# A change to a kernel

A Trainium2 kernel in Tile. Each change is traced through the code before it is run; then its result is given, and at the end why.

## The inputs

From the reference program:

~~~python
D_MODEL = 1024
BATCH = 1
SEQ = 1024
DEPTH = 2
N_MIXERS = 2
GRID_W = 64
EPS = 1e-6
ATT_HEADS = 8
ATT_KV_HEADS = 2
ATT_HEAD_DIM = 128
ATT_GROUP = ATT_HEADS // ATT_KV_HEADS
ATT_Q_BLOCK = 128
ROPE_THETA = 10000.0
ATT_Q_W = ATT_HEADS * ATT_HEAD_DIM
ATT_KV_W = ATT_KV_HEADS * ATT_HEAD_DIM
ATT_IN_W = 2 * ATT_Q_W + 2 * ATT_KV_W
GDN_QK_HEADS = 8
GDN_V_HEADS = 16
GDN_DK = 128
GDN_DV = 128
GDN_CONV = 5
GDN_CHUNK = 64
GDN_QK_W = GDN_QK_HEADS * GDN_DK
GDN_V_W = GDN_V_HEADS * GDN_DV
GDN_CONV_W = 2 * GDN_QK_W + GDN_V_W
GDN_IN_W = GDN_CONV_W + GDN_V_W + 4 * GDN_V_HEADS
D_FF = 2816
FFN_CONV = 3
kernel_name = "hybrid_axial_gqa_gated_deltanet_convffn_encoder"
_drawn_inputs = setup_inputs
def setup_inputs(seed: int = 0) -> dict:
    key = jax.random.key(seed)
    ks = jax.random.split(key, 24)
    n_attn = (DEPTH + N_MIXERS - 1) // N_MIXERS
    n_gdn = DEPTH // N_MIXERS
    f32 = jnp.float32
    def w(k, shape, fan_in):
        return jax.random.normal(k, shape, f32) * (fan_in ** -0.5)
    def gain(k, shape):
        return 1.0 + 0.02 * jax.random.normal(k, shape, f32)
    a_log = jnp.log(jax.random.uniform(ks[12], (n_gdn, 2, GDN_V_HEADS), f32, 1.0, 16.0))
    dt = jnp.exp(jax.random.uniform(ks[13], (n_gdn, 2, GDN_V_HEADS), f32,
                                    float(np.log(1e-3)), float(np.log(1e-1))))
    dt_bias = dt + jnp.log(-jnp.expm1(-dt))
    return {
        "x": jax.random.normal(ks[0], (BATCH, SEQ, D_MODEL), f32),
        "norm_mix": gain(ks[1], (DEPTH, D_MODEL)),
        "norm_ffn": gain(ks[2], (DEPTH, D_MODEL)),
        "norm_final": gain(ks[3], (D_MODEL,)),
        "attn_w_in": w(ks[4], (n_attn, D_MODEL, ATT_IN_W), D_MODEL),
        "attn_q_norm": gain(ks[5], (n_attn, ATT_HEAD_DIM)),
        "attn_k_norm": gain(ks[6], (n_attn, ATT_HEAD_DIM)),
        "attn_w_out": w(ks[7], (n_attn, ATT_Q_W, D_MODEL), ATT_Q_W),
        "gdn_w_in": w(ks[8], (n_gdn, D_MODEL, GDN_IN_W), D_MODEL),
        "gdn_conv_w": w(ks[9], (n_gdn, GDN_CONV, GDN_CONV_W), GDN_CONV),
        "gdn_conv_b": 0.02 * jax.random.normal(ks[10], (n_gdn, GDN_CONV_W), f32),
        "gdn_a_log": a_log,
        "gdn_dt_bias": dt_bias,
        "gdn_o_norm": gain(ks[14], (n_gdn, GDN_DV)),
        "gdn_w_out": w(ks[15], (n_gdn, GDN_V_W, D_MODEL), GDN_V_W),
        "ffn_w_up": w(ks[16], (DEPTH, D_MODEL, 2 * D_FF), D_MODEL),
        "ffn_conv_w": w(ks[17], (DEPTH, FFN_CONV, 2 * D_FF), FFN_CONV),
        "ffn_conv_b": 0.02 * jax.random.normal(ks[18], (DEPTH, 2 * D_FF), f32),
        "ffn_w_down": w(ks[19], (DEPTH, D_FF, D_MODEL), D_FF),
    }
def setup_inputs(seed=0):
    import zlib
    import numpy as np
    out = dict(_drawn_inputs(seed))
    spreads = {}
    factors = {'norm_mix': 3.372,
     'norm_final': 9.017,
     'attn_q_norm': 8.0,
     'attn_k_norm': 8.0,
     'gdn_conv_b': 3.17,
     'gdn_o_norm': 16.215,
     'norm_ffn': 4.991,
     'ffn_conv_b': 5.049}
    for name, (base, spread) in spreads.items():
        noise = np.random.default_rng([zlib.crc32(name.encode()), seed]).standard_normal(out[name].shape)
        drawn = base * np.exp(spread * noise) if base else spread * noise
        out[name] = __import__('jax').numpy.asarray(drawn.astype(out[name].dtype))
    for name, factor in factors.items():
        out[name] = (out[name] * factor).astype(out[name].dtype)
    return out
~~~

## The kernel

This version passes the check below. Parts that the changes do not touch are left out, as marked.

~~~python
# ... lines 1 to 4 stand in the diff
from concourse import mybir
from concourse.bass_utils import run_bass_kernel_spmd
F32 = mybir.dt.float32
F32R = mybir.dt.float32r
F16 = mybir.dt.float16
AF = mybir.ActivationFunctionType
ALU = mybir.AluOpType
AX = mybir.AxisListType
PSUM = bass.MemoryType.PSUM
DRAM = bass.MemoryType.DRAM
P = 128
S = 1024
D = 1024
KT = D // P
NC = S // P
NH = 8
EPS = 1e-6
NFF = 22
FF_GROUPS = (6, 6, 6, 4)
H2 = S // 2
HALVES = (slice(0, H2), slice(H2, S))
Q32 = [slice(32 * i, 32 * i + 32) for i in range(4)]
def flat(t):
    return t.rearrange("p a b -> p (a b)")
class Trunk:
    def __init__(self, ctx, tc, ap):
        self.tc, self.nc, self.ap = tc, tc.nc, ap
        nc = self.nc
        pool = lambda **k: ctx.enter_context(tc.tile_pool(**k))
# ... lines 34 to 40 stand in the diff
        self.power = self.const.tile([P, 16], F32, name="power")
        nc.vector.memset(self.power, -0.5)
        self.gain_mix = self.load("norm_mix", [P, 2, KT])
        self.gain_ffn = self.load("norm_ffn", [P, 2, KT])
        self.gain_final = self.load("norm_final", [P, KT])
    def load(self, name, shape, pool=None, src=None, bufs=None):
        t = (pool or self.const).tile(list(shape), F32, name=name, bufs=bufs)
        self.nc.sync.dma_start(out=t, in_=self.ap[name] if src is None else src)
        return t
    def big(self):
# ... lines 51 to 56 stand in the diff
            setattr(self, n, ctx.enter_context(self.tc.tile_pool(name=n, bufs=b, space=PSUM)))
        return ctx
    def spill(self, name, src, shape=(P, S)):
        t = self.dram.tile(list(shape), F32, name=name)
        self.nc.sync.dma_start(out=t, in_=src)
        return t
# ... lines 63 to 77 stand in the diff
        return out
    def dense(self, acc, w, ys, halves=HALVES):
        n = len(ys)
        one = len(halves) == 1
        for k, ((hi, lo), (yh, yl)) in enumerate(zip(w, ys)):
            for t, (a, y) in enumerate(((hi, yh), (hi, yl), (lo, yh))):
                for hs in halves:
                    self.nc.tensor.matmul(acc if one else acc[:, hs], lhsT=a, rhs=y[:, hs],
                                          start=(k == 0 and t == 0), stop=(k == n - 1 and t == 2))
    def pair(self, pool, tag="y", w=S):
        return (pool.tile([P, w], F32R, name=tag + "h"), pool.tile([P, w], F32R, name=tag + "l"))
    def rstd(self, tot, n, pool, tag="rs"):
        nc = self.nc
        w = tot.shape[-1]
        v, r = (pool.tile([P, w], F32, name=f"{tag}{i}_{w}", bufs=2) for i in range(2))
        nc.vector.tensor_scalar(out=v, in0=tot, scalar1=1.0 / n, scalar2=EPS, op0=ALU.mult, op1=ALU.add)
        nc.gpsimd.tensor_tensor(out=r, in0=v, in1=self.power[:, :w], op=ALU.pow)
        return r
    def lane_sums(self, acc, sq):
        for j in range(sq.shape[-1] // P):
            self.nc.tensor.matmul(acc[:, j:j + 1], lhsT=sq[:, j * P:(j + 1) * P], rhs=self.ones[:, 0:1],
                                  start=True, stop=True)
    def spread(self, r):
        bc = self.bank()
# ... lines 102 to 105 left out
    def norm(self, h, gain, tmp, ys=None, out=None):
        nc = self.nc
        for i, hs in enumerate(HALVES):
            ssq = None
            for k in range(KT):
                sq = tmp.tile([P, H2], F32, name="sq", bufs=3)
# ... lines 112 to 115 left out
            tot = self.bank()
            self.lane_sums(tot, ssq)
            bc = self.spread(self.rstd(tot[:, 0:H2 // P], D, tmp))
            for k in range(KT):
                y = tmp.tile([P, H2], F32, name="sq", bufs=3)
# ... lines 121 to 130 left out
        nc.scalar.copy(out=raw, in_=acc)
# ... lines 132 to 138 left out
    def attention(self):
        nc, tc, ap = self.nc, self.tc, self.ap
        w = ap["attn_in"]
        with ExitStack() as ctx, ExitStack() as kvs, self.banks(sp=4):
            kv = kvs.enter_context(tc.tile_pool(name="kv", bufs=1, side="right"))
            op = ctx.enter_context(tc.tile_pool(name="op", bufs=1))
            tmp = ctx.enter_context(tc.tile_pool(name="tmp", bufs=5))
            o = [op.tile([P, S], F32, name=f"o{h}") for h in range(NH)]
            gains = self.load("attn_gain", [P, 4], kv)
            ks = []
            vh = kv.tile([P, NC, 256], F32R, name="vh")
# ... lines 150 to 156 stand in the diff
                self.cos = self.load("cos", [P, S], rp)
                self.sin = self.load("sin", [P, S], rp)
                ys = [self.pair(yp) for _ in range(KT)]
                self.norm(o, self.gain_mix[:, 0], tmp, ys)
                for j in range(2):
                    acc = self.big()
                    self.dense(acc, self.weights(w[NH + j]), ys)
                    sq = tmp.tile([P, S], F32, name="t")
                    r = self.rope(acc, gains[:, 2:3], gains[:, 3:4], sq, tmp)
                    kp = self.pair(kv, f"k{j}")
                    tot = self.bank()
                    self.lane_sums(tot, sq)
                    rk = self.rstd(tot[:, :NC], P, tmp)
                    for i, hs in enumerate(HALVES):
                        bc = self.spread(rk[:, 4 * i:4 * i + 4])
# ... lines 172 to 178 stand in the diff
                        tok = slice((i + t) * P, (i + t + 1) * P)
                        for k, ((hi, lo), (yh, yl)) in enumerate(zip(wv, ys)):
                            for n, (a, b) in enumerate(((yh, hi), (yl, hi), (yh, lo))):
                                nc.tensor.matmul(acc[:, t * 256:(t + 1) * 256], lhsT=a[:, tok], rhs=b,
                                                 start=(k == 0 and n == 0), stop=(k == KT - 1 and n == 2))
# ... lines 184 to 190 left out
                for h in range(NH):
                    acc = self.big()
                    self.dense(acc, self.weights(w[h]), ys)
                    sq = tmp.tile([P, S], F32, name="t")
                    r = self.rope(acc, gains[:, 0:1], gains[:, 1:2], sq, tmp)
                    tot = self.bank()
# ... lines 197 to 200 left out
            with tc.tile_pool(name="qp", bufs=2) as qp, tc.tile_pool(name="pt", bufs=4) as ptp:
# ... lines 202 to 204 left out
            with tc.tile_pool(name="yp", bufs=KT) as yp:
                ys = [self.pair(yp) for _ in range(KT)]
# ... lines 207 to 211 left out
        for hs in HALVES:
# ... lines 213 to 215 left out
                r = tmp.tile([P, H2], F32, name="res", bufs=2)
                self.nc.sync.dma_start(out=r, in_=res(m)[:, hs])
                self.nc.vector.tensor_tensor(out=self.h[m][:, hs], in0=acc, in1=r, op=ALU.add)
    def heads(self, qd, gd, ks, vh, vl, scale, o, tmp, qp, ptp):
# ... lines 220 to 249 left out
        for g, (h, hs) in enumerate(groups):
# ... lines 251 to 256 left out
            for j in range(NC):
# ... lines 258 to 260 left out
                for i in range(4):
                    nc.tensor.transpose(out=pt[:, i * P:(i + 1) * P], in_=ps[g][i][:, j * P:(j + 1) * P],
                                        identity=self.ident)
# ... lines 264 to 269 left out
    def ffn_layer(self, layer):
        nc, tc, ap = self.nc, self.tc, self.ap
        with tc.tile_pool(name="yp", bufs=KT) as yp, tc.tile_pool(name="gp", bufs=6) as gp, \
                tc.tile_pool(name="tmp", bufs=5) as tmp, self.banks(sp=4):
            cw = self.load("ffn_cw", [P, 2 * NFF, 4], tmp, ap["ffn_cw"][layer], bufs=1)
            ys = [self.pair(yp) for _ in range(KT)]
            self.norm(self.h, self.gain_ffn[:, layer], tmp, ys)
            f0 = 0
            for gi, n in enumerate(FF_GROUPS):
# ... lines 279 to 302 left out
                else:
                    for hs in HALVES:
                        for m in range(KT):
                            acc = self.bank()
                            self.dense(acc, self.weights(w(m)), g, [hs])
                            nc.vector.tensor_tensor(out=self.h[m][:, hs], in0=acc, in1=self.h[m][:, hs], op=ALU.add)
                f0 += n
# ... lines 310 to 335 stand in the diff
            nc.scalar.activation(out=t[0], in_=t[0], func=AF.Exp, scale=-1.0)
            nc.vector.tensor_scalar(out=t[1], in0=t[0], scalar1=1.0, scalar2=None, op0=ALU.add)
            nc.scalar.activation(out=t[2], in_=t[1], func=AF.Ln)
            nc.vector.tensor_scalar(out=t[3], in0=t[1], scalar1=-1.0, scalar2=None, op0=ALU.add)
            nc.vector.tensor_tensor(out=t[0], in0=t[0], in1=t[3], op=ALU.subtract)
            nc.vector.reciprocal(out=t[1], in_=t[1])
            nc.vector.tensor_tensor(out=t[0], in0=t[0], in1=t[1], op=ALU.mult)
            nc.vector.tensor_tensor(out=t[0], in0=t[0], in1=t[2], op=ALU.add)
            sp = gt.tile([P, 2, 2, P], F32, name="sp")
            nc.vector.scalar_tensor_tensor(out=sp.rearrange("p a d m -> p (a d m)"), in0=xf, scalar=0.0, in1=t[0],
# ... lines 346 to 355 stand in the diff
                nc.tensor.matmul(tot[:, d * P:(d + 1) * P], lhsT=self.ones, rhs=g[:, d], start=True, stop=True)
            gc = gt.tile([P, 2, P], F32, name="gc")
            nc.vector.tensor_copy(out=flat(gc), in_=cum[:, :2 * P])
            self.egc, self.negc, self.ebias, self.egl, self.yds = (
                gp.tile([P, 2, P], F32, name=n) for n in ("egc", "negc", "ebias", "egl", "yds"))
# ... lines 361 to 364 left out
            nc.scalar.activation(out=flat(self.egl), in_=tot[:, :2 * P], func=AF.Exp)
            nc.vector.tensor_tensor(out=t[0][:, :2 * P], in0=tot[:, :2 * P], in1=flat(self.ebias), op=ALU.add)
            nc.scalar.activation(out=flat(self.yds), in_=t[0][:, :2 * P], func=AF.Exp)
            rows = self.bank()
            for d in range(2):
# ... lines 370 to 378 stand in the diff
        nc.scalar.activation(out=t, in_=acc, func=AF.Identity, scale=c[:, 2:3], bias=c[:, 5:6])
        for i, sh in ((0, -2), (1, -1), (3, 1), (4, 2)):
            o, a = (t[:, -sh:], acc[:, :S + sh]) if sh < 0 else (t[:, :S - sh], acc[:, sh:])
            nc.vector.scalar_tensor_tensor(out=o, in0=a, scalar=c[:, i:i + 1], in1=o, op0=ALU.mult, op1=ALU.add)
        nc.scalar.activation(out=t, in_=t, func=AF.Silu)
        return t
    def gdn_in(self, j, ys, tmp, dp):
        nc = self.nc
        w, cw = self.ap["gdn_in"], self.cw5
        pk = self.dram.tile([NC, P, 5, P], F32, name=f"pk{j}")
        self.pk.append(pk)
        def proj(i):
            acc = self.big()
            self.dense(acc, self.weights(w[i]), ys)
            return acc
# ... lines 394 to 444 stand in the diff
        return kks, qks
    def gate_rows(self, i, acc, tmp):
        z = tmp.tile([P, S], F32, name="t")
        self.nc.scalar.activation(out=z, in_=acc, func=AF.Silu)
# ... lines 449 to 481 stand in the diff
        self.negoff = self.load("negoff", [P, P], dp)
        self.lvl = self.load("lvl", [P, 2, 3, 32], dp)
        self.cw5 = self.load("gdn_cw", [P, 32, 6], dp)
        self.o_gain = self.load("gdn_gain", [P, 1], dp)
        half = {}
        for n, w in (("mask4", P), ("id32", 32), ("ident", P)):
            t = self.load(n, [P, w], dp) if n != "ident" else self.ident
# ... lines 489 to 499 stand in the diff
        every = lambda t: t.unsqueeze(1).broadcast_to([P, 16, t.shape[-1]])
        mms = lambda acc, l, r: [nc.tensor.matmul(acc[:, m], lhsT=l[:, m], rhs=r[:, m], start=True, stop=True)
                                 for m in range(16)]
        def plus(acc, l, r, base):
            for m in range(16):
# ... lines 505 to 524 stand in the diff
            acc = packed()
            plus(acc, bx, tp, id_all)
            tp = small("tp")
            nc.scalar.copy(out=flat(tp), in_=flat(acc))
        for lv in range(3):
# ... lines 530 to 539 left out
            tp = small("tp")
            nc.scalar.copy(out=flat(tp), in_=flat(acc))
        wk = dp.tile([P, 16, 32], F16, name="wk", bufs=1)
        nc.vector.transpose(out=flat(wk), in_=flat(tp))
        for q in Q32:
# ... lines 545 to 555 stand in the diff
        x64 = dp.tile([P, 16, 64], F16, name="x64", bufs=1)
        for h in range(2):
            ms = range(8 * h, 8 * h + 8)
# ... lines 559 to 565 stand in the diff
                nc.tensor.matmul(acc[b, m % 8], lhsT=w0[b, m, b], rhs=x64[b, m], start=True, stop=True)
# ... lines 567 to 668 stand in the diff
            yp = yps.enter_context(tc.tile_pool(name="yp", bufs=KT))
            ys = [self.pair(yp) for _ in range(KT)]
            xd = [self.spill(f"xd{k}", self.h[k]) for k in range(KT)]
            with tc.tile_pool(name="nt", bufs=1) as nt:
                self.norm(self.h, self.gain_mix[:, 1], nt, ys)
            self.hp.close()
            gp = right.enter_context(tc.tile_pool(name="gp", bufs=1, side="right"))
            self.gates(ys, gp)
# ... lines 677 to 697 stand in the diff
                for m in range(KT):
                    acc = self.big()
                    self.dense(acc, self.weights(ap["gdn_out"][m][:, k0:k1]), os)
                    r = tmp.tile([P, S], F32, name="t")
                    nc.sync.dma_start(out=r, in_=xd[m])
# ... lines 703 to 709 left out
            with tc.tile_pool(name="ot", bufs=2) as ot, self.banks(sp=4):
# ... lines 711 to 723 left out
    def run(self, out, start, stop):
# ... lines 725 to 732 left out
        if stop == 5:
            with tc.tile_pool(name="ft", bufs=1) as ft, self.banks(sp=4):
# ... lines 735 to 766 left out
    a["gdn_in"] = tiles(w[:, :48 * P], KT)
# ... lines 768 to 784 left out
    row, col = r[:, None] % 32, np.arange(32)[None, :]
# ... lines 786 to 797 left out
    col = np.tile(np.arange(64), 16).astype(f)
# ... lines 799 to 817 left out
~~~

## The check

Each version is built for the chip and then run in the instruction-level simulator with its race detector on. The run must end, and the outputs must be finite and agree with the reference within bounds. A version can fail by a data race, a semaphore race, a deadlock, NaN or inf, wrong values, a read of memory that it has not written, or a refusal by the build. The simulator fills memory that was never written with NaN and refuses most reads of bytes that still belong to an earlier tile. Tile gives a tile its slot at its first write; tiles of one tag take their slots in the order in which the code first writes them, while other ready work may be reordered; a deadlock over slots is found when the kernel is built. The race detector takes semaphore waits and drains, with what follows from them, as order. Queue order serves between TensorE's matmuls and transposes, except in the row-tile case below; on another engine it does not order a compute instruction's write after an earlier compute instruction's read, whatever the distance. It also counts as data races, when nothing orders them, two engines on one PSUM bank and 32-partition quadrant, reads included; two matmuls from different row tiles of one tiling mode into one bank and quadrant; and two Pool instructions in which different Q7 cores both read or both write the same 16 partitions, the cores being counted from each operand's start partition. A wait on an engine's compute instruction covers its earlier compute instructions. Most reads of SBUF or PSUM bytes last written under another tensor's name are refused, padding included.

## Change 1, to the kernel above

~~~diff
--- before.py
+++ after.py
@@ -1,4 +1,4 @@
-from contextlib import ExitStack
+from contextlib import ExitStack, contextmanager
 import numpy as np
 import concourse.bass as bass
 import concourse.tile as tile
@@ -34,7 +34,7 @@
         self.const = pool(name="const", bufs=1)
         self.dram = pool(name="dram", bufs=1, space=DRAM)
         self.mm = pool(name="mm", bufs=2, space=PSUM)
-        self.wp = pool(name="wp", bufs=4)
+        self.wp = pool(name="wp", bufs=3)
         self.ones = self.const.tile([P, P], F32, name="ones")
         nc.vector.memset(self.ones, 1.0)
         self.ident = self.load("ident", [P, P])
@@ -51,6 +51,13 @@
         return self.mm.tile([P, S], F32, name="mm")
     def bank(self):
         return self.sp.tile([P, H2], F32, name="sp")
+    @contextmanager
+    def ahead(self, n):
+        tc = self.tc
+        p = tc.cur_priority
+        q = tc.cur_priority = p - n * 100000
+        yield
+        tc.cur_priority = p + tc.cur_priority - q
     def banks(self, **bufs):
         ctx = ExitStack()
         for n, b in bufs.items():
@@ -63,15 +70,14 @@
     def split(self, src, hi, lo):
         self.nc.scalar.copy(out=hi, in_=src)
         self.nc.vector.tensor_tensor(out=lo, in0=src, in1=hi.bitcast(F32), op=ALU.subtract)
-    def weights(self, src):
+    def weights(self, src, pool=None):
         kt, n = src.shape[1], src.shape[2]
         step = H2 // n
         out = []
         for k in range(0, kt, step):
             c = min(step, kt - k)
             raw = self.wp.tile([P, H2], F32, name="w_raw", bufs=2)[:, :c * n]
-            hi = self.wp.tile([P, H2], F32R, name="w_hi")[:, :c * n]
-            lo = self.wp.tile([P, H2], F32R, name="w_lo")[:, :c * n]
+            hi, lo = (t[:, :c * n] for t in self.pair(pool or self.wp, "w", H2))
             self.nc.sync.dma_start(out=raw, in_=src[:, k:k + c].rearrange("p k n -> p (k n)"))
             self.split(raw, hi, lo)
             out += [(hi[:, i * n:(i + 1) * n], lo[:, i * n:(i + 1) * n]) for i in range(c)]
@@ -150,7 +156,8 @@
             vl = kv.tile([P, NC, 256], F32R, name="vl")
             scale = kv.tile([P, NH, NC], F32, name="scale")
             qd, gd = [], []
-            with tc.tile_pool(name="yp", bufs=KT) as yp, tc.tile_pool(name="rp", bufs=1) as rp:
+            with tc.tile_pool(name="yp", bufs=KT) as yp, tc.tile_pool(name="rp", bufs=1) as rp, \
+                    tc.tile_pool(name="wvp", bufs=4) as wvp:
                 for hs in HALVES:
                     for k in range(KT):
                         nc.sync.dma_start(out=o[k][:, hs], in_=ap["xT"][k][:, hs])
@@ -172,7 +179,7 @@
                         nc.vector.tensor_tensor(out=r[:, hs], in0=r[:, hs], in1=bc, op=ALU.mult)
                     self.split(r, *kp)
                     ks.append(kp)
-                wv = self.weights(ap["attn_v"])
+                wv = self.weights(ap["attn_v"], wvp)
                 for i in range(0, NC, 2):
                     acc = self.bank()
                     for t in range(2):
@@ -310,26 +317,26 @@
     def gates(self, ys, gp):
         nc, tc, ap = self.nc, self.tc, self.ap
         with tc.tile_pool(name="gt", bufs=1) as gt:
+            rows = gt.tile([64, S], F32, name="rows")
+            acc = self.big()[:64]
+            self.dense(acc, self.weights(ap["gdn_ab"]), ys)
+            nc.scalar.copy(out=rows, in_=acc)
             acc = self.bank()
-            wab = self.weights(ap["gdn_ab"])
             for n in range(NC):
-                tok = slice(n * P, (n + 1) * P)
-                for k, ((hi, lo), (yh, yl)) in enumerate(zip(wab, ys)):
-                    for t, (a, b) in enumerate(((yh, hi), (yl, hi), (yh, lo))):
-                        nc.tensor.matmul(acc[:, n * 64:(n + 1) * 64], lhsT=a[:, tok], rhs=b,
-                                         start=(k == 0 and t == 0), stop=(k == KT - 1 and t == 2))
-            ab = acc.rearrange("p (n d a h) -> p n d a h", n=NC, d=2, a=2)
+                nc.tensor.transpose(out=acc[:, n * 64:(n + 1) * 64], in_=rows[:, n * P:(n + 1) * P],
+                                    identity=self.ident[:64, :64])
+            ab = acc.rearrange("p (n d a j v) -> p d a j n v", n=NC, d=2, a=2, v=2)
+            heads = lambda t: t.rearrange("p (j n v) -> p j n v", j=8, n=NC)
+            every = lambda t: t.rearrange("p (j v) -> p j v", v=2).unsqueeze(2).broadcast_to([P, 8, NC, 2])
             dtb = self.load("dtb", [P, 2, 16], gt, ap["gdn_dt"].partition_broadcast(P))
             alog = self.load("alog", [P, 2, 16], gt, ap["gdn_alog"].partition_broadcast(P))
             tri = self.load("tri", [P, 2, P], gt)
             nc.scalar.activation(out=alog, in_=alog, func=AF.Exp)
+            nc.vector.tensor_scalar(out=flat(alog), in0=flat(alog), scalar1=-1.0, scalar2=None, op0=ALU.mult)
             x = gt.tile([P, 2, 2, P], F32, name="x")
             for d in range(2):
-                xa = x[:, 0, d].rearrange("p (n h) -> p n h", n=NC)
-                xb = x[:, 1, d].rearrange("p (n h) -> p n h", n=NC)
-                nc.vector.tensor_tensor(out=xa, in0=ab[:, :, d, 0], op=ALU.add,
-                                        in1=dtb[:, d].unsqueeze(1).broadcast_to([P, NC, 16]))
-                nc.vector.tensor_scalar(out=xb, in0=ab[:, :, d, 1], scalar1=-1.0, scalar2=None, op0=ALU.mult)
+                nc.vector.tensor_tensor(out=heads(x[:, 0, d]), in0=ab[:, d, 0], in1=every(dtb[:, d]), op=ALU.add)
+                nc.vector.tensor_scalar(out=heads(x[:, 1, d]), in0=ab[:, d, 1], scalar1=-1.0, scalar2=None, op0=ALU.mult)
             xf = x.rearrange("p a d m -> p (a d m)")
             t = [gt.tile([P, 512], F32, name=f"sp{i}") for i in range(4)]
             nc.vector.scalar_tensor_tensor(out=t[0], in0=xf, scalar=-1.0, in1=xf, op0=ALU.mult, op1=ALU.max)
@@ -346,10 +353,7 @@
                                            op0=ALU.max, op1=ALU.add)
             g = gt.tile([P, 2, P], F32, name="g")
             for d in range(2):
-                nc.vector.scalar_tensor_tensor(
-                    out=g[:, d].rearrange("p (n h) -> p n h", n=NC), scalar=-1.0, op0=ALU.mult, op1=ALU.mult,
-                    in0=sp[:, 0, d].rearrange("p (n h) -> p n h", n=NC),
-                    in1=alog[:, d].unsqueeze(1).broadcast_to([P, NC, 16]))
+                nc.vector.tensor_tensor(out=heads(g[:, d]), in0=heads(sp[:, 0, d]), in1=every(alog[:, d]), op=ALU.mult)
             cum, tot = self.bank(), self.bank()
             for d in range(2):
                 nc.tensor.matmul(cum[:, d * P:(d + 1) * P], lhsT=tri[:, d], rhs=g[:, d], start=True, stop=True)
@@ -370,9 +374,9 @@
                 nc.tensor.transpose(out=rows[:, d * P:(d + 1) * P], in_=gc[:, d], identity=self.ident)
             rs = gt.tile([P, 2, P], F32, name="rs")
             nc.scalar.copy(out=flat(rs), in_=rows[:, :2 * P])
-            self.grow = self.dram.tile([2, 16, NC, P], F32, name="grow")
+            self.grow = self.dram.tile([2, P, P], F32, name="grow")
             for d in range(2):
-                nc.sync.dma_start(out=self.grow[d].rearrange("h n c -> n h c"), in_=rs[:, d])
+                nc.sync.dma_start(out=self.grow[d], in_=rs[:, d])
     def conv5(self, acc, c, tmp):
         nc = self.nc
         t = tmp.tile([P, S], F32, name="t")
@@ -394,51 +398,55 @@
         def put(i, t):
             nc.sync.dma_start(out=pk[:, :, i].rearrange("n p c -> p n c"), in_=t.rearrange("p (n c) -> p n c", n=NC))
         def natural(t, i):
-            pt = self.big()
-            for n in range(NC):
-                nc.tensor.transpose(out=pt[:, n * P:(n + 1) * P], in_=t[:, n * P:(n + 1) * P], identity=self.ident)
-            r = tmp.tile([P, S], F32, name="t")
-            nc.scalar.copy(out=r, in_=pt)
-            put(i, r)
-        kq = []
-        tot = self.bank()
-        for i, c in enumerate((8 + j, j)):
-            t = self.conv5(proj(c), cw[:, c], tmp)
-            sq = tmp.tile([P, S], F32, name="t")
-            nc.scalar.activation(out=sq, in_=t, func=AF.Square)
-            self.lane_sums(tot[:, i * NC:(i + 1) * NC], sq)
-            kq.append(t)
+            for h in range(2):
+                pt = self.bank()
+                for n in range(4):
+                    nc.tensor.transpose(out=pt[:, n * P:(n + 1) * P], in_=t[:, h * H2 + n * P:h * H2 + (n + 1) * P],
+                                        identity=self.ident)
+                r = tmp.tile([P, H2], F32, name="h", bufs=2)
+                nc.scalar.copy(out=r, in_=pt)
+                nc.sync.dma_start(out=pk[4 * h:4 * h + 4, :, i].rearrange("n p c -> p n c"),
+                                  in_=r.rearrange("p (n c) -> p n c", n=4))
+        kq = [self.conv5(proj(c), cw[:, c], tmp) for c in (8 + j, j)]
+        with self.ahead(2):
+            tot = self.bank()
+            for i in range(2):
+                for h, hs in enumerate(HALVES):
+                    sq = tmp.tile([P, H2], F32, name="h", bufs=2)
+                    nc.scalar.activation(out=sq, in_=kq[i][:, hs], func=AF.Square)
+                    self.lane_sums(tot[:, i * NC + 4 * h:i * NC + 4 * h + 4], sq)
+            r = self.rstd(tot[:, :2 * NC], 1, dp)
+            self.rq.append(dp.tile([P, NC, 2], F32, name="rq", bufs=2))
+            nc.vector.tensor_scalar(out=self.rq[j], in0=r[:, NC:].unsqueeze(2).broadcast_to([P, NC, 2]),
+                                    scalar1=float(P) ** -0.5, scalar2=None, op0=ALU.mult)
+            kT, qT = kq
+            rd = self.dram.tile([NC, P], F32, name=f"rd{j}")
+            nc.sync.dma_start(out=rd.rearrange("n p -> p n"), in_=r[:, :NC])
+            for h, hs in enumerate(HALVES):
+                bc = tmp.tile([P, H2], F32, name="h", bufs=2)
+                nc.sync.dma_start(out=bc.rearrange("p (n c) -> p n c", n=4),
+                                  in_=rd[4 * h:4 * h + 4].partition_broadcast(P))
+                nc.vector.tensor_tensor(out=kT[:, hs], in0=kT[:, hs], in1=bc, op=ALU.mult)
+            put(0, kT)
+            put(1, qT)
+            kks, qks = {}, {}
+            for i in (1, 0):
+                kks[i], qks[i] = (dp.tile([P, H2], F32, name=n, bufs=3) for n in ("kks", "qks"))
+                for rhs, dst in ((kT, kks[i]), (qT, qks[i])):
+                    acc = self.bank()
+                    for n in range(4):
+                        tok = slice((4 * i + n) * P, (4 * i + n + 1) * P)
+                        nc.tensor.matmul(acc[:, n * P:(n + 1) * P], lhsT=kT[:, tok], rhs=rhs[:, tok], start=True, stop=True)
+                    if rhs is kT:
+                        chunks = lambda t: t.rearrange("p (n c) -> p n c", n=4)
+                        nc.vector.tensor_tensor(out=chunks(dst), in0=chunks(acc), op=ALU.mult,
+                                                in1=self.negoff.unsqueeze(1).broadcast_to([P, 4, P]))
+                    else:
+                        nc.scalar.copy(out=dst, in_=acc)
         z = lambda e: self.gate_rows(2 * j + e, proj(32 + 2 * j + e), tmp)
         z(0)
-        r = self.rstd(tot[:, :2 * NC], 1, dp)
-        nc.vector.tensor_scalar(out=r[:, NC:], in0=r[:, NC:], scalar1=float(P) ** -0.5, scalar2=None, op0=ALU.mult)
-        pt = self.bank()
-        nc.tensor.transpose(out=pt[:2 * NC, :P], in_=r, identity=self.ident)
-        rr = dp.tile([2 * NC, P], F32, name="rr", bufs=1)
-        nc.vector.tensor_copy(out=rr, in_=pt[:2 * NC, :P])
-        rd = self.spill(f"rd{j}", rr, (2 * NC, P))
-        for i, t in enumerate(kq):
-            bc = tmp.tile([P, S], F32, name="t")
-            nc.sync.dma_start(out=bc.rearrange("p (n c) -> p n c", n=NC),
-                              in_=rd[i * NC:(i + 1) * NC].partition_broadcast(P))
-            nc.vector.tensor_tensor(out=t, in0=t, in1=bc, op=ALU.mult)
-            put(i, t)
-        kT, qT = kq
-        kks = dp.tile([P, S], F32, name="kks", bufs=1)
-        qks = dp.tile([P, S], F32, name="qks", bufs=1)
-        for rhs, dst in ((kT, kks), (qT, qks)):
-            acc = self.big()
-            for n in range(NC):
-                tok = slice(n * P, (n + 1) * P)
-                nc.tensor.matmul(acc[:, tok], lhsT=kT[:, tok], rhs=rhs[:, tok], start=True, stop=True)
-            if dst is kks:
-                nc.vector.tensor_tensor(out=kks.rearrange("p (n c) -> p n c", n=NC), op=ALU.mult,
-                                        in0=acc.rearrange("p (n c) -> p n c", n=NC),
-                                        in1=self.negoff.unsqueeze(1).broadcast_to([P, NC, P]))
-            else:
-                nc.scalar.copy(out=qks, in_=acc)
+        z(1)
         natural(kT, 2)
-        z(1)
         for e in range(2):
             i = 16 + 2 * j + e
             natural(self.conv5(proj(i), cw[:, i], tmp), 3 + e)
@@ -449,33 +457,30 @@
         self.zd[i] = self.spill(f"zd{i}", z)
     def decay(self, j, d, kks, qks, dp):
         nc = self.nc
-        ah = dp.tile([P, 16, P], F16, name="ah", bufs=1)
-        al = dp.tile([P, 16, P], F16, name="al", bufs=1)
-        prs = []
-        for hf in range(2):
-            pr = dp.tile([P, 8, P], F32, name="pr", bufs=3)
+        ah, al, prs = {}, {}, {}
+        for i in (range(4) if d == 0 else range(3, -1, -1)):
+            if i // 2 not in ah:
+                ah[i // 2], al[i // 2] = (dp.tile([P, 8, P], F16, name=n, bufs=3) for n in ("ah", "al"))
+            pr = prs[i] = dp.tile([P, 4, P], F32, name="pr", bufs=6)
+            m0 = 16 * j + 4 * i
+            nc.sync.dma_start(out=pr, in_=self.grow[d, m0:m0 + 4].partition_broadcast(P))
+            for m in range(4):
+                nc.vector.scalar_tensor_tensor(out=pr[:, m], in0=pr[:, m], in1=self.maskneg[:, d],
+                                               scalar=self.ebias[:, d, m0 + m:m0 + m + 1], op0=ALU.add, op1=ALU.add)
+            nc.scalar.activation(out=pr, in_=pr, func=AF.Exp)
             prn = pr.rearrange("p (n v) c -> p n v c", v=2)
-            for v in range(2):
-                nc.sync.dma_start(out=prn[:, :, v], in_=self.grow[d, 2 * j + v, 4 * hf:4 * hf + 4].partition_broadcast(P))
-            for n in range(4):
-                for v in range(2):
-                    m = (4 * hf + n) * 16 + 2 * j + v
-                    nc.vector.scalar_tensor_tensor(out=prn[:, n, v], in0=prn[:, n, v], in1=self.maskneg[:, d],
-                                                   scalar=self.ebias[:, d, m:m + 1], op0=ALU.add, op1=ALU.add)
-            nc.scalar.activation(out=flat(pr), in_=flat(pr), func=AF.Exp)
-            bc = lambda t: (t[:, hf * H2:(hf + 1) * H2].rearrange("p (n c) -> p n c", n=4).unsqueeze(2)
-                            .broadcast_to([P, 4, 2, P]))
-            at = dp.tile([P, 8, P], F32, name="at", bufs=1)
+            bc = lambda t: (t[i // 2][:, (i % 2) * 256:(i % 2) * 256 + 256].rearrange("p (n c) -> p n c", n=2)
+                            .unsqueeze(2).broadcast_to([P, 2, 2, P]))
+            at = dp.tile([P, 4, P], F32, name="at", bufs=1)
             nc.vector.tensor_tensor(out=at.rearrange("p (n v) c -> p n v c", v=2), in0=prn, in1=bc(kks), op=ALU.mult)
             nc.vector.tensor_tensor(out=prn, in0=prn, in1=bc(qks), op=ALU.mult)
-            hs = slice(8 * hf, 8 * hf + 8)
-            nc.scalar.copy(out=ah[:, hs], in_=at)
-            nc.vector.tensor_tensor(out=al[:, hs], in0=at, in1=ah[:, hs], op=ALU.subtract)
-            prs.append(pr)
+            hi, lo = (t[i // 2][:, 4 * (i % 2):4 * (i % 2) + 4] for t in (ah, al))
+            nc.scalar.copy(out=hi, in_=at)
+            nc.vector.tensor_tensor(out=lo, in0=at, in1=hi, op=ALU.subtract)
         return ah, al, prs
     def delta_buffers(self, dp):
         nc = self.nc
-        self.zb = {n: dp.tile([P, 16, P], F16, name=n, bufs=1) for n in ("ax", "bx", "ap", "t0", "w0")}
+        self.zb = {n: dp.tile([P, 16, P], F16, name=n, bufs=1) for n in ("ax", "bx", "t0", "w0")}
         for n in self.zb:
             nc.vector.memset(self.zb[n], 0.0)
         self.maskneg = self.load("maskneg", [P, 2, P], dp)
@@ -489,11 +494,12 @@
             half[n] = dp.tile([P, w], F16, name=n + "_16", bufs=1)
             nc.vector.tensor_copy(out=half[n], in_=t)
         self.mask4, self.id32, self.ident16 = half["mask4"], half["id32"], half["ident"]
-        self.nident16 = dp.tile([P, P], F16, name="nident16", bufs=1)
-        nc.vector.tensor_scalar(out=self.nident16, in0=self.ident, scalar1=-1.0, scalar2=None, op0=ALU.mult)
+        self.nident16, self.twice16 = (dp.tile([P, P], F16, name=n, bufs=1) for n in ("nident16", "twice16"))
+        for t, f in ((self.nident16, -1.0), (self.twice16, 2.0)):
+            nc.vector.tensor_scalar(out=t, in0=self.ident, scalar1=f, scalar2=None, op0=ALU.mult)
     def inverse(self, d, ah, al, dp):
         nc = self.nc
-        ax, bx, apb, t0, w0 = (self.zb[n] for n in ("ax", "bx", "ap", "t0", "w0"))
+        ax, bx, t0, w0 = (self.zb[n] for n in ("ax", "bx", "t0", "w0"))
         up = [(Q32[i], Q32[i + 1]) for i in (0, 2)]
         dn = [(Q32[i + 1], Q32[i]) for i in (0, 2)]
         a, b = (slice(0, 64), slice(64, 128)) if d == 0 else (slice(64, 128), slice(0, 64))
@@ -505,20 +511,18 @@
                 nc.tensor.matmul(acc[:, m], lhsT=l[:, m], rhs=r[:, m], start=(m == 0), stop=False)
             nc.tensor.matmul(flat(acc), lhsT=self.ident16, rhs=base, start=False, stop=True)
         packed = lambda: self.ip.tile([P, 16, 32], F32, name="ip")
-        small = lambda n: dp.tile([P, 16, 32], F16, name=n, bufs=2)
-        for r, c in (dn if d == 0 else up):
-            nc.gpsimd.memset(apb[r, :, c], 0.0)
+        small = lambda n: dp.tile([P, 16, 32], F16, name=n, bufs=2 if n == "tp" else 1)
         for r, c in (up if d == 0 else dn):
             nc.gpsimd.memset(t0[r, :, c], 0.0)
         for r, c in (dn if d == 0 else up) + (up if d == 0 else dn):
             nc.gpsimd.memset(w0[r, :, c], 0.0)
         nc.gpsimd.memset(t0[a, :, b], 0.0)
         nc.gpsimd.memset(w0[b, :, a], 0.0)
-        for q in Q32:
-            nc.vector.tensor_copy(out=ax[q, :, q], in_=ah[q, :, q])
-        for s, c in (up if d == 0 else dn):
-            nc.vector.tensor_copy(out=apb[s, :, c], in_=ah[s, :, c])
-        nc.vector.tensor_tensor(out=bx, in0=ah, in1=every(self.mask4), op=ALU.mult)
+        for h in ah:
+            hs = slice(8 * h, 8 * h + 8)
+            for q in Q32:
+                nc.vector.tensor_copy(out=ax[q, hs, q], in_=ah[h][q, :, q])
+            nc.vector.tensor_tensor(out=bx[:, hs], in0=ah[h], in1=every(self.mask4)[:, hs], op=ALU.mult)
         id_all = every(self.id32)
         tp = id_all
         for k in range(3):
@@ -545,11 +549,16 @@
             nc.vector.tensor_copy(out=w0[q, :, q], in_=wk[q])
             nc.vector.tensor_copy(out=t0[q, :, q], in_=tp[q])
         acc = packed()
-        mms(acc, apb, tp)
         x = small("x")
-        nc.scalar.copy(out=flat(x), in_=flat(acc))
+        for c, r in (dn if d == 0 else up):
+            for m in range(16):
+                nc.tensor.matmul(acc[c, m], lhsT=ah[m // 8][r, m % 8, c], rhs=tp[r, m], start=True, stop=True)
+        for c, r in (dn if d == 0 else up):
+            nc.scalar.copy(out=x[c], in_=acc[c])
         acc = packed()
-        mms(acc, w0, x)
+        for c, r in (dn if d == 0 else up):
+            for m in range(16):
+                nc.tensor.matmul(acc[c, m], lhsT=w0[c, m, c], rhs=x[c, m], start=True, stop=True)
         for r, c in (dn if d == 0 else up):
             nc.scalar.copy(out=t0[r, :, c], in_=acc[r])
             nc.vector.transpose(out=w0[c, :, r], in_=t0[r, :, c])
@@ -559,7 +568,7 @@
             hs = slice(8 * h, 8 * h + 8)
             acc = self.ip.tile([P, 8, 64], F32, name="ip")
             for m in ms:
-                nc.tensor.matmul(acc[b, m % 8], lhsT=ah[a, m, b], rhs=t0[a, m, a], start=True, stop=True)
+                nc.tensor.matmul(acc[b, m % 8], lhsT=ah[h][a, m % 8, b], rhs=t0[a, m, a], start=True, stop=True)
             nc.scalar.copy(out=x64[b, hs], in_=acc[b])
             acc = self.ip.tile([P, 8, 64], F32, name="ip")
             for m in ms:
@@ -567,102 +576,110 @@
                 nc.tensor.matmul(acc[a, m % 8], lhsT=x64[b, m], rhs=w0[b, m, b], start=True, stop=True)
             nc.scalar.copy(out=t0[b, hs, a], in_=acc[b])
             nc.scalar.copy(out=w0[a, hs, b], in_=acc[a])
-        ws = [dp.tile([P, 8, P], F32, name="w", bufs=3) for _ in range(2)]
+        ws = {}
         for h in (range(4) if d == 0 else range(3, -1, -1)):
             ms = range(4 * h, 4 * h + 4)
             hs = slice(4 * h, 4 * h + 4)
             acc = self.ip.tile([P, 4, P], F32, name="ip")
             for m in ms:
-                nc.tensor.matmul(acc[:, m % 4], lhsT=ah[:, m], rhs=t0[:, m], start=(m % 4 == 0), stop=False)
-                nc.tensor.matmul(acc[:, m % 4], lhsT=al[:, m], rhs=t0[:, m], start=False, stop=False)
-            nc.tensor.matmul(flat(acc), lhsT=self.nident16, rhs=flat(t0[:, hs]), start=False, stop=False)
-            nc.tensor.matmul(flat(acc), lhsT=self.ident16, start=False, stop=True,
-                             rhs=self.ident16.unsqueeze(1).broadcast_to([P, 4, P]))
+                nc.tensor.matmul(acc[:, m % 4], lhsT=ah[h // 2][:, m % 8], rhs=t0[:, m], start=(m % 4 == 0), stop=False)
+                nc.tensor.matmul(acc[:, m % 4], lhsT=al[h // 2][:, m % 8], rhs=t0[:, m], start=False, stop=False)
+            nc.tensor.matmul(flat(acc), lhsT=self.nident16, rhs=flat(t0[:, hs]), start=False, stop=True)
             r = dp.tile([P, 4, P], F16, name="r", bufs=2)
             nc.scalar.copy(out=r, in_=acc)
             acc = self.ip.tile([P, 4, P], F32, name="ip")
             for m in ms:
                 nc.tensor.matmul(acc[:, m % 4], lhsT=r[:, m % 4], rhs=w0[:, m], start=(m % 4 == 0), stop=False)
-            nc.tensor.matmul(flat(acc), lhsT=self.ident16, rhs=flat(w0[:, hs]), start=False, stop=True)
-            nc.scalar.copy(out=ws[h // 2][:, 4 * (h % 2):4 * (h % 2) + 4], in_=acc)
+            nc.tensor.matmul(flat(acc), lhsT=self.twice16, rhs=flat(w0[:, hs]), start=False, stop=True)
+            ws[h] = dp.tile([P, 4, P], F32, name="w", bufs=6)
+            nc.scalar.copy(out=ws[h], in_=acc)
         return ws
     def chain(self, j, d, ws, prs, o, dp):
         nc = self.nc
-        st = dp.tile([P, 2, P], F32, name="st", bufs=2)
-        sf = flat(st)
+        st = dp.tile([P, 2, P], F32, name="st", bufs=1)
+        sd = dp.tile([P, 2, P], F32, name="sd", bufs=1)
         for t in range(NC):
             n = t if d == 0 else NC - 1 - t
-            hf, i = n // 4, 2 * (n % 4)
-            w, pr = ws[hf], prs[hf]
-            col = lambda tile_, e: tile_[:, d, n * 16 + 2 * j + e: n * 16 + 2 * j + e + 1]
+            q, i, m = n // 2, 2 * (n % 2), 16 * j + 2 * n
+            on = o[n // 4][:, n % 4]
+            w, pr = ws[q], prs[q]
+            col = lambda tile_, e: tile_[:, d, m + e: m + e + 1]
             c = dp.tile([P, 5, P], F32, name="c", bufs=2)
             nc.sync.dma_start(out=c, in_=self.pk[j][n])
             kT, qT, kn, v = c[:, 0], c[:, 1], c[:, 2], c[:, 3:5]
+            if t < NC - 1:
+                kd = dp.tile([P, 2, P], F32, name="kd", bufs=1)
+                for e in range(2):
+                    nc.gpsimd.tensor_scalar(out=kd[:, e], in0=kn, scalar1=col(self.yds, e), scalar2=1.0,
+                                            op0=ALU.mult, op1=ALU.mult)
+                    if t:
+                        nc.gpsimd.tensor_scalar(out=sd[:, e], in0=st[:, e], scalar1=col(self.egl, e), scalar2=1.0,
+                                                op0=ALU.mult, op1=ALU.mult)
             if t:
                 a = self.cp.tile([P, 2, 2, P], F32, name="cp")
-                nc.tensor.matmul(a[:, 0], lhsT=kT, rhs=sf, start=True, stop=True)
-                nc.tensor.matmul(a[:, 1], lhsT=qT, rhs=sf, start=True, stop=True)
-                r = dp.tile([P, 2, P], F32, name="r0", bufs=2)
+                nc.tensor.matmul(a[:, 0], lhsT=kT, rhs=flat(st), start=True, stop=True)
+                nc.tensor.matmul(a[:, 1], lhsT=qT, rhs=flat(st), start=True, stop=True)
+                r = dp.tile([P, 2, P], F32, name="r0", bufs=1)
                 for e in range(2):
                     nc.vector.scalar_tensor_tensor(out=r[:, e], in0=a[:, 0, e], scalar=col(self.negc, e), in1=v[:, e],
                                                    op0=ALU.mult, op1=ALU.add)
                 for e in range(2):
                     if d == 0:
-                        nc.scalar.activation(out=o[:, n, e], in_=a[:, 1, e], func=AF.Identity, scale=col(self.egc, e))
+                        nc.scalar.activation(out=on[:, e], in_=a[:, 1, e], func=AF.Identity, scale=col(self.egc, e))
                     else:
-                        nc.vector.scalar_tensor_tensor(out=o[:, n, e], in0=a[:, 1, e], scalar=col(self.egc, e),
-                                                       in1=o[:, n, e], op0=ALU.mult, op1=ALU.add)
+                        nc.vector.scalar_tensor_tensor(out=on[:, e], in0=a[:, 1, e], scalar=col(self.egc, e),
+                                                       in1=on[:, e], op0=ALU.mult, op1=ALU.add)
             else:
                 r = v
             b = self.cp.tile([P, 2, 2, P], F32, name="cp")
             for e in range(2):
                 nc.tensor.matmul(b[:, 0, e], lhsT=w[:, i + e], rhs=r[:, e], start=True, stop=True)
-            y = dp.tile([P, 2, P], F32, name="y", bufs=2)
+            y = dp.tile([P, 2, P], F32, name="y", bufs=1)
             nc.scalar.copy(out=y, in_=b[:, 0])
             if t < NC - 1:
-                yd = dp.tile([P, 2, P], F32, name="yd", bufs=2)
+                cc = self.cp.tile([P, 2, P], F32, name="cp")
                 for e in range(2):
-                    nc.vector.tensor_scalar(out=yd[:, e], in0=b[:, 0, e], scalar1=col(self.yds, e), scalar2=None,
-                                            op0=ALU.mult)
-                cc = self.cp.tile([P, 2, P], F32, name="cp")
-                nc.tensor.matmul(cc, lhsT=kn, rhs=yd, start=True, stop=True)
+                    nc.tensor.matmul(cc[:, e], lhsT=kd[:, e], rhs=y[:, e], start=True, stop=True)
                 if t == 0:
                     nc.scalar.copy(out=st, in_=cc)
                 else:
-                    for e in range(2):
-                        nc.vector.scalar_tensor_tensor(out=st[:, e], in0=st[:, e], scalar=col(self.egl, e),
-                                                       in1=cc[:, e], op0=ALU.mult, op1=ALU.add)
+                    nc.vector.tensor_tensor(out=st, in0=cc, in1=sd, op=ALU.add)
             for e in range(2):
                 nc.tensor.matmul(b[:, 1, e], lhsT=pr[:, i + e], rhs=y[:, e], start=True, stop=True)
             if t == 0 and d == 0:
-                nc.scalar.copy(out=o[:, n], in_=b[:, 1])
+                nc.scalar.copy(out=on, in_=b[:, 1])
             else:
-                nc.vector.tensor_tensor(out=o[:, n], in0=b[:, 1], in1=o[:, n], op=ALU.add)
+                nc.vector.tensor_tensor(out=on, in0=b[:, 1], in1=on, op=ALU.add)
     def head_out(self, j, o, dp):
         nc = self.nc
-        of = o.rearrange("p n e c -> p (n e) c")
-        ss = dp.tile([P, 16], F32, name="ss", bufs=1)
-        for h in range(4):
-            sq = dp.tile([P, 4, P], F32, name="ho", bufs=1)
-            hs = slice(4 * h, 4 * h + 4)
-            nc.scalar.activation(out=sq, in_=of[:, hs], func=AF.Square)
-            nc.vector.tensor_reduce(out=ss[:, hs], in_=sq, op=ALU.add, axis=AX.X)
-        rs = self.rstd(ss, P, dp, tag="ro")
-        nc.vector.tensor_tensor(out=of, in0=of, in1=rs.unsqueeze(2).broadcast_to([P, 16, P]), op=ALU.mult)
-        for e in range(2):
-            od = self.dram.tile([P, S], F32, name=f"od{2 * j + e}")
-            for i, hs in enumerate(HALVES):
-                z = dp.tile([P, H2], F32, name="ho", bufs=1)
+        od = [self.dram.tile([P, S], F32, name=f"od{2 * j + e}") for e in range(2)]
+        for i in (1, 0):
+            hs = HALVES[i]
+            ss = dp.tile([P, 8], F32, name="ss", bufs=1)
+            of = o[i].rearrange("p n e c -> p (n e) c")
+            for m in range(8):
+                sq = dp.tile([P, P], F32, name="sq", bufs=1)
+                nc.scalar.activation(out=sq, in_=of[:, m], func=AF.Square, accum_out=ss[:, m:m + 1])
+            rq = self.rq[j][:, 4 * i:4 * i + 4].rearrange("p n e -> p (n e)")
+            for _ in range(2):
+                nc.vector.tensor_tensor(out=ss, in0=ss, in1=rq, op=ALU.mult)
+            rs = self.rstd(ss, P, dp, tag="ro")
+            nc.vector.tensor_tensor(out=rs, in0=rs, in1=rq, op=ALU.mult)
+            for m in range(8):
+                nc.gpsimd.tensor_scalar(out=of[:, m], in0=of[:, m], scalar1=rs[:, m:m + 1], scalar2=1.0,
+                                        op0=ALU.mult, op1=ALU.mult)
+            for e in range(2):
+                z = dp.tile([P, H2], F32, name="z", bufs=1)
                 nc.sync.dma_start(out=z, in_=self.zd[2 * j + e][:, hs])
-                pt = self.cp.tile([P, H2], F32, name="cp")
+                pt = self.bank()
                 for n in range(4):
-                    nc.tensor.transpose(out=pt[:, n * P:(n + 1) * P], in_=o[:, 4 * i + n, e], identity=self.ident)
+                    nc.tensor.transpose(out=pt[:, n * P:(n + 1) * P], in_=o[i][:, n, e], identity=self.ident)
                 nc.vector.scalar_tensor_tensor(out=z, in0=pt, scalar=self.o_gain, in1=z, op0=ALU.mult, op1=ALU.mult)
-                nc.sync.dma_start(out=od[:, hs], in_=z)
-            self.od.append(od)
+                nc.sync.dma_start(out=od[e][:, hs], in_=z)
+        self.od += od
     def gdn(self):
         nc, tc, ap = self.nc, self.tc, self.ap
-        self.pk, self.zd, self.od = [], {}, []
+        self.pk, self.rq, self.zd, self.od = [], [], {}, []
         with ExitStack() as left, ExitStack() as right:
             nb = left.enter_context(self.banks(sp=4))
             yps = left.enter_context(ExitStack())
@@ -677,21 +694,24 @@
             nb.close()
             nb = left.enter_context(self.banks(sp=1, ip=1, cp=2))
             dp = right.enter_context(tc.tile_pool(name="dp", bufs=1, side="right"))
-            tmp = right.enter_context(tc.tile_pool(name="tmp", bufs=4, side="right"))
+            tmp = right.enter_context(tc.tile_pool(name="tmp", bufs=3, side="right"))
             self.delta_buffers(dp)
-            grams = self.gdn_in(0, ys, tmp, dp)
+            tc.cur_priority += 1000000
+            grams = {0: self.gdn_in(0, ys, tmp, dp)}
             for j in range(8):
-                o = dp.tile([P, NC, 2, P], F32, name="o", bufs=1)
-                for d in range(2):
-                    ah, al, prs = self.decay(j, d, *grams, dp)
-                    ws = self.inverse(d, ah, al, dp)
-                    self.chain(j, d, ws, prs, o, dp)
-                self.head_out(j, o, dp)
                 if j < 7:
-                    grams = self.gdn_in(j + 1, ys, tmp, dp)
+                    grams[j + 1] = self.gdn_in(j + 1, ys, tmp, dp)
                 if j == 6:
                     yps.close()
                     oy = left.enter_context(tc.tile_pool(name="oy", bufs=KT))
+                o = [dp.tile([P, 4, 2, P], F32, name="o", bufs=3) for _ in range(2)]
+                for d in range(2):
+                    with self.ahead(4):
+                        ah, al, prs = self.decay(j, d, *grams[j], dp)
+                        ws = self.inverse(d, ah, al, dp)
+                    with self.ahead(2):
+                        self.chain(j, d, ws, prs, o, dp)
+                self.head_out(j, o, dp)
             for i, (k0, k1) in enumerate(((0, 8), (8, 14))):
                 os = self.split_rows(self.od[k0:k1], oy, tmp)
                 nxt = []
~~~

### Trace

1. The diff, in order.
- `wp` drops to 3 buffers. `ahead` shifts `tc.cur_priority`. `weights` can take a pool, with tags `wh`/`wl`. Attention adds `wvp` (4).
- `gates` projects to a [64, S] row tile, transposes it, reorders columns to m = 16j+2n+v, and makes `grow` [2, P, P].
- `gdn_in`: half-width `h` tiles, q left unnormalised, new `rq`, `rd` written transposed, and `kks`/`qks` as halves with 3 buffers each.
- `decay` works in quarters: `pr` 6, `ah`/`al` 3, `at` 1.
- `inverse` drops `ap`, uses 32-row matmuls, and adds `twice16`; `w` becomes 6 quarters.
- `chain`: `kd` and `sd` on Pool, with `st` single. `head_out` folds in `rq`. `gdn` issues `gdn_in(j+1)` before pair j is used.

2. Do three weight buffers suffice? For n=128, `step` = 4 and kt=8 gives two pairs, consumed by the following `dense`. `gdn_ab` has n=64, step 8, one pair. `attn_v` has n=256, step 2, four pairs held across its token loop, and `wvp` has four. The FFN up-projection lines are left out.

3. Gates. `acc = self.big()[:64]` gets 64 output rows in two 512-column matmul sets, one bank each. Eight transposes of [64,128] with `ident[:64,:64]` fill 8×64 = 512 columns of one bank. The `ab` view then yields [j,n,v] with steps 2, 64, 1, three free dims; `every` has steps 2, 0, 1. Only `ab` is in PSUM, so DVE has one PSUM input. `alog` is negated once, which replaces the old `scalar=-1.0`.

4. Do all consumers follow the new column order? `grow[d, m0:m0+4]` with m0 = 16j+4i covers chunks 2i and 2i+1, both v. `ebias` uses m0+m. `chain` uses `m = 16 * j + 2 * n` and quarter `q = n // 2`, inner `2 * (n % 2)`. For j=3, n=5, e=1: column 59; quarter i=2 starts at 56, inner index 3. They match.

5. `kks` slots. Tiles in order: #1 (j0, half 1), #2 (j0, half 0), #3 (j1, half 1), #4 (j1, half 0). #4 needs #1's slot, but #1's last reader is `decay(0, 1)`, later in the code. Is this a cycle? `decay(0,1)` runs i=3,2 first, both on half 1, so it must reach i=2. By then it needs `pr` tiles 1 to 6 (six exist) and `ah` tiles 1 to 3 (three exist); `at` is used and freed within each trip. None needs `chain(0,0)` or PSUM. The stalled write holds the only `sp` bank, but decay, inverse and chain use none, `ip` and `cp`.

6. The same for a middle j=3. `decay(3,1,i=3)` takes `pr` #29, which waits for #23 of `chain(2,1)`. `ah` #15 waits for #12 of `inverse(2,1)`. Both precede `gdn_in(4)` in code. `chain(2,1)` needs `o` tiles; the second one of j=2 waits for `head_out(1)`, whose `sp` banks come before those of `gdn_in(3)`. Every chain goes back to earlier code, so no cycle closes. At j=7 there is no further `gdn_in`; at j=6 `yps.close()` follows `gdn_in(7)`, the last reader of `ys`.

7. Tag `t` with three slots: kT, qT, z(0), then z(1). z(1) can take a slot from qT, whose `put(1, qT)` and qks matmuls come earlier. kT lives to `natural(kT, 2)`. The conv tile for e=0 can take a freed z slot, so no wait points forward. `h` tiles are each consumed before the second next one.

8. q scaling. `kq` is (k, q), so `r[:, NC:]` belongs to q. Output is linear in q per token, and tokens sit on partitions in `o`, as in `rq`. `ss` times `rq` twice, rstd, then times `rq` equals normalising q first, with the same eps. `rq` has two buffers: the write for j+1 waits for `head_out(j-1)`, earlier.

9. `rd.rearrange("n p -> p n")` is an element-strided destination: 1024 four-byte elements, far below 65,535 per engine. The Trainium skill's DMA page says such a last dim lowers to one descriptor per element, slow but no wrong result. Each element is named once. The read back through the same DRAM tile is tracked.

10. 32-row matmuls. For d=0, (c,r) = (Q1,Q0) and (Q3,Q2): row tiles 0 and 64 write quadrants 1 and 3 of one bank. Different row tiles of one tiling mode in one bank and quadrant would collide when nothing orders them; the Trainium skill's PSUM page makes bank × quadrant the unit, and here the quadrants differ. The second `acc` is row Q1 into Q1 and Q3 into Q3. With `ip=1` it waits for both ACT copies of the first. `x` is written on Q1, Q3 and read only there. For d=1 starts 32 and 96 are legal tile positions. The old product with `apb` gave the same block ah[Q0,Q1]ᵀ·tp[Q0].

11. Residual form. New r = old r − I, and `twice16` restores the identity. Does F16 rounding near −1 spoil refinement? `negoff` and the mask leave a strictly triangular matrix by its name and use, so t0's diagonal should be 1 and that entry exact; off-diagonals round as before. The values of `negoff` are left out.

12. Chain. `cc[:, e]` = (kn·yds)ᵀy equals knᵀ(yds·y). `sd` is read from `st` at t≥1, after t=0 wrote `st` entire; at t=7 neither is needed. Pool operands are SBUF, all starting at partition 0, so Q7 cores keep their own partitions. `cp`: `cc` takes `a`'s slot after its readers; `b` survives.

13. Space in the GDN phase, changed parts only, KiB. Before: wp 20, tmp 16, zb 20, kks/qks 8, rr 0.5, ah/al 8, pr 12, at 4, w 12, st 2, r0/y/yd 6, o 8, ho 2, x 2 = 120.5. After: 16, 16, 16, 12, 0, 12, 12, 2, 12, st/sd 2, kd/r0/y 3, 12, z/sq 2.5, x 1 = 118.5, plus about 0.5 for `twice16` and `rq`. It shrinks. PSUM is 4+1+1+2 = 8 banks, unchanged. Attention grows by 16 − 4 = 12; its total cannot be formed, as the rope tiles are left out.

14. `head_out`: `accum_out=ss[:, m:m+1]` writes all eight columns before the multiply reads `ss`. Its `bank()` transposes read `o[i]` after the Pool scaling through tracked accesses.

15. Weighing. The riskiest new access is the write of `kks` #4 ahead of its slot's readers, closed by the `range(3, -1, -1)` order with `pr` at 6 and `ah` at 3. Next is the row-tile pair, closed by disjoint quadrants. Remaining doubt is attention space and unseen lines. A pass is forecast.

Verdict before the run: it passes the check (chance of passing: 77 in 100).

### Result

The version passed the check.

## Why change 1 passed

A near version deadlocked:

~~~text
DeadlockException: Deadlock detected!
Tile res_4665 (needed by I-4666, InstDMACopy from kernel.py::224) is waiting for a slot of tag 'res' (without tag= or offset=, a tile's tag is its name) of pool 'tmp' (bufs=2); all of that tag's slots are held by res_4585, res_4625.
Tile w_hi_506 (needed by I-509, InstTensorCopy from kernel.py::71) is waiting for a slot of tag 'w_hi' (without tag= or offset=, a tile's tag is its name) of pool 'wp' (bufs=3); all of that tag's slots are held by w_hi_488, w_hi_494, w_hi_500.
[cut]
~~~

From that version to this one:

~~~diff
--- before.py
+++ after.py
@@ -71,5 +71,5 @@
         self.nc.scalar.copy(out=hi, in_=src)
         self.nc.vector.tensor_tensor(out=lo, in0=src, in1=hi.bitcast(F32), op=ALU.subtract)
-    def weights(self, src):
+    def weights(self, src, pool=None):
         kt, n = src.shape[1], src.shape[2]
         step = H2 // n
@@ -78,6 +78,5 @@
             c = min(step, kt - k)
             raw = self.wp.tile([P, H2], F32, name="w_raw", bufs=2)[:, :c * n]
-            hi = self.wp.tile([P, H2], F32R, name="w_hi")[:, :c * n]
-            lo = self.wp.tile([P, H2], F32R, name="w_lo")[:, :c * n]
+            hi, lo = (t[:, :c * n] for t in self.pair(pool or self.wp, "w", H2))
             self.nc.sync.dma_start(out=raw, in_=src[:, k:k + c].rearrange("p k n -> p (k n)"))
             self.split(raw, hi, lo)
@@ -158,5 +157,6 @@
             scale = kv.tile([P, NH, NC], F32, name="scale")
             qd, gd = [], []
-            with tc.tile_pool(name="yp", bufs=KT) as yp, tc.tile_pool(name="rp", bufs=1) as rp:
+            with tc.tile_pool(name="yp", bufs=KT) as yp, tc.tile_pool(name="rp", bufs=1) as rp, \
+                    tc.tile_pool(name="wvp", bufs=4) as wvp:
                 for hs in HALVES:
                     for k in range(KT):
@@ -180,5 +180,5 @@
                     self.split(r, *kp)
                     ks.append(kp)
-                wv = self.weights(ap["attn_v"])
+                wv = self.weights(ap["attn_v"], wvp)
                 for i in range(0, NC, 2):
                     acc = self.bank()
~~~

The easiest place to break is `self.wp = pool(name="wp", bufs=3)`. For `attn_v`, `vh` is 256 wide, so `step = H2 // n` is 2 and eight k-tiles make four hi/lo pairs. Every token slice of the V loop runs k over all eight. The first slice therefore needs the fourth pair, while the first pair is read again by the last slice. All four must be live together.

The original kernel allowed that with `bufs=4`. Here `tc.tile_pool(name="wvp", bufs=4) as wvp` and `wv = self.weights(ap["attn_v"], wvp)` supply four slots per tag apart from `wp`. For n = 128 two pairs are enough, so three in `wp` serve the other printed calls.

The near version lacks exactly this. Its message has `w_hi_506` waiting for a slot of tag 'w_hi' in `wp` (bufs=3), held by `w_hi_488`, `w_hi_494` and `w_hi_500`: a fourth tile against three slots. It does not name the readers; the V matmuls are likely. `res_4665` is likely waiting downstream. The build found this, so no program reached a chip. The rule comes from the message and the code: a tag's live tiles may not exceed its `bufs`.

The trace in hindsight. The forecast was right. Step 2 decided it: "four pairs held across its token loop, and `wvp` has four" recounts to 512 // 256 = 2 and 8 / 2 = 4. It did not add that three would deadlock, and step 15 ranked the `kks` wait as riskiest instead.

Step 12 is false in "at t=7 neither is needed", said of `sd` and `st`: under `if t:` the matmuls with `rhs=flat(st)` still read `st` at t=7; only its update stops.

Step 13's sums recount to 120.5 and 118.5 KiB. The pass settles its open attention total, and, for the simulator only, step 11's guess about the unprinted `negoff`. Step 2's FFN up-projection rested on left-out lines.

To carry over. When a change lowers a weight pool's `bufs`, count for each caller the tiles of a tag that are read together in its loop, from the operand's real width, and check that the pool it uses has that many slots.
